# A change to a kernel

A Trainium2 kernel in Tile. Each change is traced through the code before it is run; then its result is given, and at the end why.

## The inputs

From the reference program:

~~~python
D_MODEL = 1024
BATCH = 1
SEQ = 512
DEPTH = 1
D_MIX = D_MODEL
D_ATTN = D_MIX // 2
D_SSM = D_MIX - D_ATTN
ATTN_HEADS = 4
ATTN_QK_DIM = D_ATTN // (2 * ATTN_HEADS)
ATTN_V_DIM = D_ATTN // ATTN_HEADS
SSM_GROUP_WIDTH = 16
SSM_GROUPS = D_SSM // SSM_GROUP_WIDTH
SSM_STATE = 64
D_IN_PROJ = 3 * D_ATTN + D_SSM
N_EXPERTS = 32
TOP_K = 4
D_FF = D_MODEL
SWIGLU_LIMIT = 7.0
SWIGLU_ALPHA = 1.702
Q_BLOCK = 128
MOE_BLOCK = 128
RMS_EPS = 1e-6
DT_MIN = 1e-3
DT_MAX = 1e-1
MASK_VALUE = -1e30
kernel_name = 'hybrid_diffattn_s5_moe_block'
~~~

The reference program's inputs, by name, type and shape:

~~~text
x: float32 [1, 512, 1024]
c: float32 [1, 1024]
w_ada: float32 [1, 1024, 6144]
b_ada: float32 [1, 6144]
norm1_g: float32 [1, 1024]
w_in: float32 [1, 1024, 2048]
lq1: float32 [1, 64]
lk1: float32 [1, 64]
lq2: float32 [1, 64]
lk2: float32 [1, 64]
subln_g: float32 [1, 128]
ssm_a_re: float32 [1, 32, 64]
ssm_a_im: float32 [1, 32, 64]
ssm_log_dt: float32 [1, 32]
ssm_b_re: float32 [1, 32, 64, 16]
ssm_b_im: float32 [1, 32, 64, 16]
ssm_c_re: float32 [1, 32, 16, 64]
ssm_c_im: float32 [1, 32, 16, 64]
ssm_d: float32 [1, 512]
w_glu: float32 [1, 512, 512]
b_glu: float32 [1, 512]
w_out: float32 [1, 1024, 1024]
norm2_g: float32 [1, 1024]
w_router: float32 [1, 1024, 32]
b_router: float32 [1, 32]
w1: float32 [1, 32, 1024, 2048]
b1: float32 [1, 32, 2048]
w2: float32 [1, 32, 1024, 1024]
b2: float32 [1, 32, 1024]
final_g: float32 [1024]
~~~

## The kernel

This version passes the check below. Parts that the changes do not touch are left out, as marked.

~~~python
import math
from contextlib import ExitStack
import concourse.bass as bass
import concourse.tile as tile
from concourse import mybir
from concourse._compat import with_exitstack
F32 = mybir.dt.float32
F32R = mybir.dt.float32r
BF16 = mybir.dt.bfloat16
I32 = mybir.dt.int32
U32 = mybir.dt.uint32
AF = mybir.ActivationFunctionType
OP = mybir.AluOpType
AX = mybir.AxisListType
DRAM = bass.MemoryType.DRAM
PSUM = bass.MemoryType.PSUM
P = 128
D = 1024
KT = 8
S = 512
NT = 4
H = 4
G = 32
GP = 16
CW = 16
T = 8
J = 64
NE = 32
EPS = 1e-6
SWIGLU_LIMIT = 7.0
NHEAVY = 13
NRAW = 7
AHEAD = 3
LAMBDA_INIT = 0.8 - 0.6 * math.exp(-0.3 * 0)
RND = 12582912.0
TWO_PI = 2.0 * math.pi
PI_A = 6.28125
PI_B = float.fromhex('0x1.fb5p-10')
PI_C = TWO_PI - PI_A - PI_B
@with_exitstack
def decoder_block_kernel(ctx: ExitStack, tc: tile.TileContext, A, out):
    nc = tc.nc
    V, ACT, PE, POOL, SP = nc.vector, nc.scalar, nc.tensor, nc.gpsimd, nc.sync
    cst = ctx.enter_context(tc.tile_pool(name="cst", bufs=1))
    ring = ctx.enter_context(tc.tile_pool(name="ring", bufs=1, reuse_waits="tile"))
    drm = ctx.enter_context(tc.tile_pool(name="drm", bufs=1, space=DRAM))
    def raw_tile():
        return ring.tile([P, 2048], F32, name="raw", tag="raw", bufs=4)
    ident = cst.tile([P, P], F32, name="ident")
    ones = cst.tile([P, P], F32, name="ones")
    V.memset(ones, 1.0)
    h2_d = drm.tile([S, D], F32, name="h2_d")
    x1_d = drm.tile([S, D], F32, name="x1_d")
    mod_d = drm.tile([4, D], F32, name="mod_d")
    pre_ctx = ExitStack()
    pre = pre_ctx.enter_context(tc.tile_pool(name="pre", bufs=1))
    att_ctx = ExitStack()
    att = att_ctx.enter_context(tc.tile_pool(name="att", bufs=1, side="right"))
    pp_ctx = ExitStack()
    pp = pp_ctx.enter_context(tc.tile_pool(name="pp", bufs=1, space=PSUM))
    turn_hl = dict(A=-1, B=0)
    def split_tile(t, dt=F32R):
        return ring.tile([P, 2048], dt, name="h" + t, tag="h" + t, bufs=dict(A=3, B=3)[t])
    def hl_tile(t, dt=F32R):
        turn_hl[t] = (turn_hl[t] + 1) % 4
        n = dict(A=3, B=3)[t]
        if turn_hl[t] < n:
            return split_tile(t, dt)
        return pre.tile([P, 2048], dt, name="hl" + t, tag="hl" + t, bufs=4 - n)
    def ps_mm():
        return pp.tile([P, 512], F32, name="mm", tag="mm", bufs=2)
    def ps_tp():
        return pp.tile([P, 512], F32, name="tp", tag="tp", bufs=2)
    def ps_sa():
        return pp.tile([P, 512], F32, name="sa", tag="sa", bufs=3)
    def ps_gv():
        return pp.tile([P, 512], F32, name="gv", tag="gv", bufs=1)
    def t2():
        return att.tile([P, 512], F32, name="t2", tag="T2", bufs=4)
    def t4(*shape):
        return pre.tile([P] + list(shape or (D,)), F32, name="t4", tag="T4", bufs=3)
    def tt(o, a, b, op):
        V.tensor_tensor(o, a, b, op=op)
    def small(name):
        return att.tile([P, GP], F32, name=name)
    def cmul(orr, oi, ar, ai, br, bi, t1):
        tt(t1, ai, bi, OP.mult)
        tt(orr, ar, br, OP.mult)
        tt(orr, orr, t1, OP.subtract)
        tt(t1, ai, br, OP.mult)
        tt(oi, ar, bi, OP.mult)
        tt(oi, oi, t1, OP.add)
    jp = att.tile([P, P], I32, name="jp", tag="T2", bufs=4)
    POOL.iota(jp, pattern=[[1, P]], base=0, channel_multiplier=-1)
    qT = att.tile([P, H, S], F32, name="qT")
    kTt = att.tile([P, H, S], F32, name="kTt")
    vt = att.tile([P, NT, 512], F32, name="vt")
    V.tensor_scalar(ident, jp, 0.0, None, op0=OP.is_equal)
    identb = att.tile([P, P], BF16, name="identb")
    V.tensor_copy(identb, ident)
    maskb = att.tile([P, P], BF16, name="maskb")
    V.tensor_scalar(maskb, jp, 0.0, -1e30, op0=OP.is_gt, op1=OP.mult)
    vec = pre.tile([32, P], F32, name="vec", tag="ga", bufs=1)
    ACT.dma_start(vec[0:8], A['c'].rearrange("o (k p) -> (o k) p", p=P))
    xts = []
    for t2_ in range(2):
        xt = pre.tile([P, 2, D], F32, name="xt", tag="xt", bufs=2)
# ... lines 108 to 111 left out
    vec2 = att.tile([41, P], F32, name="vec2", tag="T2", bufs=4)
    ldt = pre.tile([GP, 2], F32, name="ldt")
# ... lines 114 to 118 left out
    vg = att.tile([4, P], F32, name="vg", tag="T2", bufs=4)
# ... lines 120 to 122 left out
    bt = att.tile([P, 2, GP, CW], F32, name="bt", tag="T2", bufs=4)
    ctt = att.tile([P, 2, GP, CW], F32, name="ctt")
# ... lines 125 to 128 left out
    col = pre.tile([P, 32], F32, name="col")
    V.tensor_copy(col, pv[:, 0:32])
    c_col, n1_col, bsh, bsc = col[:, 0:8], col[:, 8:16], col[:, 16:24], col[:, 24:32]
    cs = pre.tile([P, KT], F32, name="cs")
    ACT.activation(cs, c_col, AF.Tanh, scale=0.5)
    V.scalar_tensor_tensor(cs, cs, 1.0, c_col, op0=OP.add, op1=OP.mult)
    V.tensor_scalar(cs, cs, 0.5, None, op0=OP.mult)
    csz = att.tile([P, KT, 32], F32, name="csz")
    POOL.memset(csz, 0.0)
    V.tensor_copy(csz[:, :, 0], cs)
    V.tensor_scalar(bsc, bsc, 1.0, None, op0=OP.add)
# ... lines 140 to 142 left out
    col2 = pre.tile([P, 41], F32, name="col2")
    V.tensor_copy(col2, pv2[:, 0:41])
    are, aim, bglu_col, sub_col, dsk = col2[:, 0:16], col2[:, 16:32], col2[:, 32:36], col2[:, 36:37], col2[:, 37:41]
    hbg = pre.tile([P, 4], F32, name="hbg")
    V.tensor_scalar(hbg, bglu_col, 0.5, None, op0=OP.mult)
    sub08 = pre.tile([P, 1], F32, name="sub08")
    V.tensor_scalar(sub08, sub_col, 1.0 - LAMBDA_INIT, None, op0=OP.mult)
    mhalf = pre.tile([P, 4], F32, name="mhalf")
    V.memset(mhalf, -0.5)
    edt = pre.tile([GP, 2], F32, name="edt")
    ACT.activation(edt, ldt, AF.Exp)
    dtb = pre.tile([GP, 2, 64], F32, name="dtb", tag="ga", bufs=1)
# ... lines 155 to 159 left out
    ss = pre.tile([P, NT], F32, name="ss")
    rstd = pre.tile([P, NT], F32, name="rstd")
# ... lines 162 to 183 left out
    u_d = drm.tile([4, T, P, J], F32, name="u_d")
    def proj_T(weights, evac):
        wh, wl = weights
        for f in range(2):
            ps = ps_mm()
            for k in range(KT):
                a, b = wh[:, k, f * P:(f + 1) * P], wl[:, k, f * P:(f + 1) * P]
                PE.matmul(ps, a, hh[:, k], start=(k == 0), stop=False)
                PE.matmul(ps, a, hl[:, k], start=False, stop=False)
                PE.matmul(ps, b, hh[:, k], start=False, stop=(k == KT - 1))
            evac(f, ps)
    hh = pre.tile([P, KT, S], F32R, name="hh", tag="hh")
    hl = pre.tile([P, KT, S], F32R, name="hl", tag="hlo")
    ab = pre.tile([P, 2, KT], F32, name="ab")
    psu = [ps_gv()] + [ps_sa() for _ in range(3)]
    def modulation(kp):
# ... lines 200 to 210 left out
        ga = pre.tile([P, 2, 256], F32, name="ga", tag="T4", bufs=3)
# ... lines 212 to 219 left out
    def feature_rows(k):
        if k % 2 == 0:
            hf2[0] = t4(2, 512)
        pt = ps_tp()
        for t in range(NT):
            PE.transpose(pt[:, t * P:(t + 1) * P], xts[t][:, k * P:(k + 1) * P], ident)
        hf = hf2[0][:, k % 2]
        ACT.activation(hf, pt, AF.Identity, scale=ab[:, 0, k:k + 1], bias=ab[:, 1, k:k + 1])
        ACT.activation(hh[:, k], hf, AF.Copy)
        V.tensor_tensor(hl[:, k], hf, hh[:, k].bitcast(F32), op=OP.subtract)
    def features(k):
        for f in range(4):
            fs_ = slice((f % 2) * P, (f % 2 + 1) * P)
            a, b = uw[f // 2][0][:, k, fs_], uw[f // 2][1][:, k, fs_]
            PE.matmul(psu[f], a, hh[:, k], start=(k == 0), stop=False)
            PE.matmul(psu[f], a, hl[:, k], start=False, stop=False)
            PE.matmul(psu[f], b, hh[:, k], start=False, stop=(k == KT - 1))
# ... lines 237 to 242 left out
    V.tensor_scalar(kk, kk, RND, None, op0=OP.subtract)
# ... lines 244 to 252 left out
    pw = pre.tile([P, 2, T, GP], F32, name="pw", tag="pw", bufs=1)
    tmp = pre.tile([P, 4, GP], F32, name="tmp", tag="tmp", bufs=1)
# ... lines 255 to 258 left out
    def cpow(o, n, a, b):
        bc = (lambda z: pw[:, z, b:b + 1].to_broadcast([P, n, GP]))
        cmul(pw[:, 0, o:o + n], pw[:, 1, o:o + n], pw[:, 0, a:a + n], pw[:, 1, a:a + n],
             bc(0), bc(1), tmp[:, 0:n])
# ... lines 263 to 269 left out
    un = pre.tile([P, 2, 2, GP], F32, name="un", tag="un", bufs=1)
# ... lines 271 to 289 left out
    bb = att.tile([P, 2, GP, CW], F32, name="bb")
    t16 = t2()[:, 0:256].rearrange("p (g c) -> p g c", c=CW)
    def bro(x):
        return x[:, :, None].to_broadcast([P, GP, CW])
    cmul(bb[:, 0], bb[:, 1], bt[:, 0], bt[:, 1], bro(fr), bro(fi), t16)
    bb1 = att.tile([P, 2, GP, CW], F32, name="bb1", tag="T2", bufs=4)
# ... lines 296 to 334 left out
    pwr = pre.tile([P, 2, T, GP], F32, name="pwr", tag="ga", bufs=1)
    for i in range(T):
        V.tensor_copy(pwr[:, :, i], pw[:, :, T - 1 - i])
    FT = [hl_tile("B", F32) for _ in range(2)]
# ... lines 339 to 350 left out
    ut = pre.tile([P, G, J], F32, name="ut", tag="xt", bufs=2)
# ... lines 352 to 354 left out
    def U(g):
        return ut[:, g]
    for i, n in enumerate(('ssm_c_re', 'ssm_c_im')):
        ct = pre.tile([P, 4, 2, 64], F32, name="ct", tag="T4", bufs=3)
# ... lines 359 to 370 left out
    lq = att.tile([1, 4, 64], F32, name="lq", tag="T2", bufs=4)
    for i, n in enumerate(('lq1', 'lk1', 'lq2', 'lk2')):
        POOL.dma_start(lq[:, i], A[n])
    lp = att.tile([1, 2, 64], F32, name="lp", tag="T2", bufs=4)
    V.tensor_tensor(lp, lq[:, 0::2], lq[:, 1::2], op=OP.mult)
    ls = pre.tile([1, 2], F32, name="ls")
    V.tensor_reduce(ls, lp, axis=AX.X, op=OP.add)
# ... lines 378 to 383 left out
    nlam = pre.tile([P, 1], F32, name="nlam")
    V.tensor_copy(nlam, pl[:, 0:1])
    sx = hl_tile("B", F32).rearrange("p (z g j) -> p z g j", z=2, j=J)
    st = pre.tile([P, 2, GP, J], F32, name="st", tag="T8", bufs=1)
# ... lines 388 to 415 left out
    def mod_rows(b2):
# ... lines 417 to 430 left out
        mrow = att.tile([P, 512], F32, name="mrow", tag="T2", bufs=4)
        POOL.memset(mrow, 0.0)
        POOL.dma_start(mrow[0:P:32], A['b_ada'][:, c0:c0 + 2 * D].rearrange("o (j n) -> (o j) n", n=512))
        V.tensor_tensor(mrow, mrow, ps, op=OP.add)
        SP.dma_start(mod_d[2 * b2:2 * b2 + 2].rearrange("b (j n) -> (b j) n", n=512), mrow[0:P:32])
    def ev_q(half):
        return lambda f, ps: ACT.activation(qT[:, 2 * half + f], ps, AF.Copy, scale=0.125)
    def ev_k(half):
        return lambda f, ps: ACT.activation(kTt[:, 2 * half + f], ps, AF.Copy)
    def proj_v(half):
        wh, wl = proj_weights(1024 + 256 * half)
        for t in range(NT):
            ps = ps_mm()
            ts = slice(t * P, (t + 1) * P)
            for k in range(KT):
                PE.matmul(ps[:, 0:256], hh[:, k, ts], wh[:, k], start=(k == 0), stop=False)
                PE.matmul(ps[:, 0:256], hh[:, k, ts], wl[:, k], start=False, stop=False)
                PE.matmul(ps[:, 0:256], hl[:, k, ts], wh[:, k], start=False, stop=(k == KT - 1))
            ACT.activation(vt[:, t, 256 * half:256 * (half + 1)], ps[:, 0:256], AF.Copy)
    later_rows = [mod_rows(0), mod_rows(1)]
    def some_rows(n):
        for _ in range(n):
            if later_rows and next(later_rows[0], 0) == 0:
                later_rows.pop(0)
    wr = pre.tile([P, KT, NE], F32, name="wr", tag="pw", bufs=1)
    ACT.dma_start(wr, A['w_router'][0].rearrange("(k p) n -> p k n", p=P))
    br = pre.tile([1, NE], F32, name="br")
    ACT.dma_start(br, A['b_router'])
    mask = cst.tile([P, NT, NE], BF16, name="mask")
    Gt = cst.tile([P, NT, NE], F32, name="Gt")
    wo = A['w_out'][0].rearrange("(k p) n -> p k n", p=P)
    WOH, WOL = [], []
# ... lines 463 to 477 left out
    def attend(i, h, pr, sm2):
        nk = (i + 1) * P
        qs = slice(i * P, (i + 1) * P)
        mx = pre.tile([P, 4], F32, name="mx", tag="mx", bufs=3)
# ... lines 482 to 499 left out
        aT = t2()
        ACT.activation(aT[:, 0:nk], pt[:, 0:nk], AF.Copy)
        return aT
    def attend_pair(i, half, prs, sm4):
        nk = (i + 1) * P
        qs = slice(i * P, (i + 1) * P)
        mx = pre.tile([P, 4], F32, name="mx", tag="mx", bufs=3)
        ra = pre.tile([P, 4], F32, name="ra", tag="mx", bufs=3)
# ... lines 508 to 529 left out
        aT = t2().rearrange("p (h k) -> p h k", h=2)
        ACT.activation(aT[:, :, 0:nk], pt[:, :, 0:nk], AF.Copy)
        return [aT[:, f] for f in range(2)]
    def attend_tile(i, half):
        sm4 = pre.tile([P, 2, 2], F32, name="sm4", tag="sm4", bufs=3)
        hs = slice(2 * half, 2 * half + 2)
        pav = ps_gv()[:, 0:256]
        pr2 = hl_tile("A", F32) if i < 2 else pre.tile([P, 2048], F32, name="pr", tag="xt", bufs=2)
# ... lines 538 to 546 left out
        so = pre.tile([P, 2], F32, name="so", tag="so", bufs=2)
        ro = pre.tile([P, 2], F32, name="ro", tag="ro", bufs=2)
# ... lines 549 to 567 left out
    def split_first():
        for h in range(2):
            ACT.activation(mh[:, h], qT[:, h], AF.Copy)
            V.tensor_tensor(ml[:, h], qT[:, h], mh[:, h].bitcast(F32), op=OP.subtract)
    def out_tile(t):
        ts = slice(t * P, (t + 1) * P)
        xh_ = pre.tile([P, 2 * D], F32, name="xh", tag="xt", bufs=2)
# ... lines 575 to 577 left out
        pss = [ps_sa(), ps_sa()] if t % 2 else [ps_mm(), ps_mm()]
# ... lines 579 to 587 left out
        s2 = pre.tile([P, 2], F32, name="s2", tag="s2", bufs=2)
# ... lines 589 to 595 left out
        r2 = pre.tile([P, 2], F32, name="r2", tag="r2", bufs=2)
# ... lines 597 to 604 left out
    def route(t, xh_, r2):
# ... lines 606 to 614 left out
        lg = pre.tile([P, 5, NE], F32, name="lg", tag="ga", bufs=1)
        m8 = pre.tile([P, 16], F32, name="m8", tag="m8", bufs=2)
# ... lines 617 to 631 left out
    imp_d = drm.tile([P, 512], F32, name="imp_d")
    M = []
    def impulse_first():
        M.extend(hl_tile("B", F32) for _ in range(2))
# ... lines 636 to 639 left out
        bbp = pre.tile([P, 2, GP, 32], F32, name="bbp", tag="T4", bufs=3)
# ... lines 641 to 643 left out
        dd = pre.tile([P, 5, CW], F32, name="dd", tag="ga", bufs=1)
# ... lines 645 to 657 left out
        p4 = ps.rearrange("p (q n) -> p q n", q=4)
# ... lines 659 to 667 left out
    y_d = drm.tile([4, T, P, J], F32, name="y_d")
# ... lines 669 to 693 left out
        V.tensor_scalar(sg, sg, 0.5, 0.5, op0=OP.mult, op1=OP.add)
# ... lines 695 to 701 left out
    mh = pre.tile([P, KT, S], F32R, name="mh", tag="hh")
    ml = pre.tile([P, KT, S], F32R, name="ml", tag="hlo")
    proj_T(wq0, ev_q(0))
    proj_T(proj_weights(768), ev_k(1))
    EE = [hl_tile("B", F32) for _ in range(2)]
# ... lines 707 to 731 left out
    zt = pre.tile([P, 4, 512], F32, name="zt", tag="T8", bufs=1)
# ... lines 733 to 747 left out
    more = ctx.enter_context(tc.tile_pool(name="more", bufs=1, side="right"))
# ... lines 749 to 753 left out
    def weight_tile():
        if turn[0] < 0:
            return loop_weights()
        turn[0] += 1
        if (turn[0] - 1) % NRAW >= NRAW - 4:
            return raw_tile()
        return more.tile([P, 2048], F32, name="raw2", tag="raw2", bufs=NRAW - 4)
    def load(eidx, c):
        w = weight_tile()
        SP.dma_start(w, w1r[eidx, c] if c < 8 else w2r[eidx, c - 8])
        return w
    early = {c: load(0, c) for c in range(7)}
    wi = more.tile([P, 256], I32, name="wi", tag="gg", bufs=1)
    POOL.iota(wi, pattern=[[1, 256]], base=0, channel_multiplier=-1)
    tri = more.tile([P, 256], BF16, name="tri")
    V.tensor_scalar(tri, wi, 0.0, None, op0=OP.is_ge)
    iot = more.tile([P, 512], F32, name="iot")
    POOL.iota(iot, pattern=[[1, 512]], base=0, channel_multiplier=0, allow_small_or_imprecise_dtypes=True)
    io1 = iot[:, None, 1:P + 1]
    io2, io128 = (iot[:, None, i:i + 64].to_broadcast([P, 2, 64]) for i in (1, 129))
    pcol = more.tile([P, NT], F32, name="pcol")
    POOL.iota(pcol, pattern=[[P, NT]], base=0, channel_multiplier=1, allow_small_or_imprecise_dtypes=True)
    ecol = more.tile([P, 2], F32, name="ecol")
    for i in range(4):
        V.tensor_scalar(ecol[32 * i:32 * i + 32, 0:1], pcol[32 * i:32 * i + 32, 0:1], -32.0 * i, None, op0=OP.add)
    is0 = more.tile([P, 1], F32, name="is0")
    V.tensor_scalar(is0, ecol[:, 0:1], 0.0, None, op0=OP.is_equal)
    selrow = {}
    for light in (False, True):
        sr_ = more.tile([P, P], F32, name="selrow%d" % light)
        V.memset(sr_, 1.0)
        if light:
            V.memset(sr_[0:64, 64:128], 0.0)
            V.memset(sr_[64:128, 0:64], 0.0)
        selrow[light] = sr_
    b1r = more.tile([P, D], F32, name="b1r", tag="gg", bufs=1)
# ... lines 790 to 793 left out
    b1t = more.tile([P, D], F32R, name="b1t")
    ACT.activation(b1t, b1r, AF.Copy)
    for u in range(2):
        o = 64 * u + 32
        V.tensor_tensor(b1t[o:o + 32], b1r[o:o + 32], b1t[o:o + 32].bitcast(F32), op=OP.subtract)
    rt = pre.tile([24, P], F32, name="rt", tag="ga", bufs=1)
    for i, v in enumerate((mod_d[2:3], A['norm2_g'], mod_d[1:2])):
# ... lines 801 to 803 left out
    rtc = pre.tile([P, 3, KT], F32, name="rtc", tag="un", bufs=1)
# ... lines 805 to 807 left out
    for k in range(KT):
        PE.matmul(pbr[:, 0:NE], rtc[:, 2, k:k + 1].to_broadcast([P, P]), wr[:, k], start=(k == 0), stop=False)
    PE.matmul(pbr[:, 0:NE], ones[0:1, :], br, start=False, stop=True)
    br2 = pre.tile([P, NE], F32, name="br2", tag="tmp", bufs=1)
    V.tensor_copy(br2, pbr[:, 0:NE])
    V.tensor_tensor(wr, wr, rtc[:, 0, :, None].to_broadcast([P, KT, NE]), op=OP.mult)
    g1b = pre.tile([P, D], F32, name="g1b", tag="T4", bufs=3)
    SP.dma_start(g1b, mod_d[0:1].to_broadcast([P, D]))
    rows = pre.tile([P, 2, D], F32, name="rows", tag="T8", bufs=1)
    gs2, sh2 = rows[:, 0], rows[:, 1]
    SP.dma_start(sh2, mod_d[1:2].to_broadcast([P, D]))
    SP.dma_start(gs2, A['norm2_g'].to_broadcast([P, D]))
    sc2 = t4()
    SP.dma_start(sc2, mod_d[2:3].to_broadcast([P, D]))
    V.scalar_tensor_tensor(gs2, sc2, 1.0, gs2, op0=OP.add, op1=OP.mult)
    halves = {}
    def split(w):
        if id(w) in halves:
            return halves.pop(id(w))
        wh, wl = split_tile("A"), split_tile("B")
        ACT.activation(wh, w, AF.Copy)
        V.tensor_tensor(wl, w, wh.bitcast(F32), op=OP.subtract)
        return wh, wl
    tiles = []
# ... lines 832 to 837 left out
    mp = ctx.enter_context(tc.tile_pool(name="mp", bufs=1, space=PSUM, reuse_waits="tile"))
    def ps_g():
        if turn[0] < 0:
            return ps_m()
        return mp.tile([P, 512], F32, name="pg", tag="pg", bufs=6)
    def ps_m():
        return mp.tile([P, 512], F32, name="pm", tag="pm", bufs=2)
    tb0 = more.tile([P, NT, 4], F32R, name="tb0")
    V.tensor_copy(tb0[:, :, 2:4], pcol[:, :, None].to_broadcast([P, NT, 2]))
    mo = None
    def slots_of(oh, light, posc, pat, tab, width, pool):
        for t in range(NT):
            V.tensor_scalar(oh[:, t].rearrange("p (a q) -> p a q", a=2 if light else 1), pat, posc(t), None,
                            op0=OP.is_equal)
        pm = ps_m()
        for t in range(NT):
            PE.matmul(pm[:, 0:width], oh[:, t], tab[:, t], start=(t == 0), stop=(t == NT - 1))
        ms = pool.tile([P, 66], F32, name="ms", tag="ms", bufs=2 if pool is mo else 1)
        V.tensor_copy(ms[:, 0:width], pm[:, 0:width])
        tid = pool.tile([P, 1], U32, name="tid", tag="tid", bufs=2 if pool is mo else 1)
        V.tensor_copy(tid, ms[:, width - 2:width - 1])
        return ms, tid
    pc = ps_m()
    first_t = more.tile([P, D], F32R, name="first_t", tag="gg", bufs=1)
    oh0 = first_t[:, 0:512].rearrange("p (t q) -> p t q", t=NT)
    pos_t = first_t[:, 512:640].rearrange("p (t e) -> p t e", t=NT)
    first_ms = more.tile([P, 4], F32, name="first_ms")
    first_id = more.tile([P, 1], U32, name="first_id")
    pm = ps_m()
    pmg = ps_g()
    for t in range(NT):
# ... lines 869 to 871 left out
        V.tensor_tensor(pos_t[:, t], pc[:, t * NE:(t + 1) * NE], mask[:, t], op=OP.mult)
        V.tensor_scalar(oh0[:, t].rearrange("p (a q) -> p a q", a=2), io2, pos_t[:, t, 0:1].bitcast(F32), None, op0=OP.is_equal)
        PE.matmul(pm[:, 0:2], oh0[:, t], tb0[:, t, 2:4], start=(t == 0), stop=(t == NT - 1))
    V.tensor_copy(first_id, pm[:, 0:1])
    V.tensor_copy(first_ms[:, 2:4], pm[:, 0:2])
    ACT.activation(tb0[:, :, 0:1], Gt[:, :, 0:1], AF.Copy)
    V.tensor_tensor(tb0[:, :, 1:2], Gt[:, :, 0:1], tb0[:, :, 0:1].bitcast(F32), op=OP.subtract)
    for t in range(NT):
        PE.matmul(pmg[:, 0:2], oh0[:, t], tb0[:, t, 0:2], start=(t == 0), stop=(t == NT - 1))
    V.tensor_copy(first_ms[:, 0:2], pmg[:, 0:2])
    def first_gate(ms, g):
        V.tensor_tensor(g, ms[:, 0:1], ms[:, 1:2], op=OP.add)
    pre_ctx.close()
    mo = ctx.enter_context(tc.tile_pool(name="mo", bufs=1, reuse_waits="tile"))
    acc = mo.tile([P, NT, D], F32, name="acc")
# ... lines 887 to 889 left out
    def prepare(light, posc, ghi, selc, pat, tab, width, found=None):
        B = Block()
        B.light = light
        z = "l" if light else "h"
        B.meta = meta = mo.tile([P, 4], F32, name="meta", tag="meta" + z, bufs=3)
        if found is None:
            found = slots_of(mo.tile([P, NT, P], F32R, name="oh", tag="oh", bufs=1), light, posc, pat, tab, width, mo)
        ms, tid = found
        n = 64 if light else P
        B.units = {}
        xg = mo.tile([P, D], F32, name="xg", tag="xg", bufs=2)
        POOL.indirect_dma_start(out=xg[0:n], out_offset=None, in_=h2_d[:, :],
                                in_offset=bass.IndirectOffsetOnAxis(ap=tid[0:n, :1], axis=0))
        B.gate = meta[:, 0:1]
        ghi(ms, B.gate)
        V.tensor_copy(meta[:, 1:2], ms[:, width - 2:width - 1])
        B.xg, B.n, B.selc = xg, n, selc
        return B
    def rows_of(B):
        z, n = ("l", 2) if B.light else ("h", 1)
        B.oT = mo.tile([P, 512], F32R, name="oT", tag="oT" + z, bufs=n)
        V.tensor_scalar(B.oT, iot, B.meta[:, 1:2], None, op0=OP.is_equal)
    def prepare2(B):
        light, xg, n, selc = B.light, B.xg, B.n, B.selc
        sel = mo.tile([P, P], F32R, name="sel", tag="sel%d" % light, bufs=2)
        V.tensor_scalar(sel, selrow[light], selc, None, op0=OP.mult)
        B.sel = sel
        if light:
            xT = mo.tile([P, KT, 64], F32, name="xTl", tag="xTl", bufs=2)
            B.aT = mo.tile([P, KT, 64], F32, name="aTl", tag="aTl", bufs=2)
            pt = ps_m()
            for k in range(KT):
                PE.transpose(pt[:, k * 64:(k + 1) * 64], xg[0:64, k * P:(k + 1) * P], ident[0:64, 0:64])
            ACT.activation(xT, pt.rearrange("p (k q) -> p k q", q=64), AF.Copy)
        else:
            xT = mo.tile([P, 2, KT, P], F32R, name="xT", tag="xT", bufs=1)
            B.aT = mo.tile([P, 2, KT, P], F32R, name="aT", tag="aT", bufs=1)
            for hf in range(2):
                pt = ps_m()
                for k in range(4):
                    kk_ = 4 * hf + k
                    PE.transpose(pt[:, k * P:(k + 1) * P], xg[:, kk_ * P:(kk_ + 1) * P], ident)
                pv4 = pt.rearrange("p (k q) -> p k q", q=P)
                ks = slice(4 * hf, 4 * hf + 4)
                ACT.activation(xT[:, 0, ks], pv4, AF.Copy)
                V.tensor_tensor(xT[:, 1, ks], pv4, xT[:, 0, ks].bitcast(F32), op=OP.subtract)
        B.xT = xT
        return B
    class Stream:
        last = None
        def __init__(self):
            self.first = True
        def matmul(self, *args, **kw):
            ins = PE.matmul(*args, **kw)
            if Stream.last is not None and self.first:
                tc.add_manual_dep(ins.ins, Stream.last.ins.name,
                                  mybir.DependencyInfo(mybir.DependencyClass.NoSync, mybir.DependencyReason.DATA),
                                  reason="the order of the chunks")
            self.first = False
            Stream.last = ins
            return ins
    def up_heavy(B, k, wh, wl, pss):
        ST = Stream()
        if k == 0:
            for u in range(2):
                us = slice(64 * u, 64 * u + 64)
                for half in range(2):
                    PE.matmul(pss[2 * u + half], B.sel[us], b1t[us, half * 512:(half + 1) * 512],
                              start=True, stop=False)
        for n in range(4):
            ns = slice(n * 512, (n + 1) * 512)
# ... lines 961 to 964 left out
    def up_light(B, k, w, pss):
        ST = Stream()
        if k == 0:
            for half in range(2):
                PE.matmul(pss[half], B.sel, b1t[:, half * 512:(half + 1) * 512], start=True, stop=False)
        for half in range(2):
            for u in range(2):
                o = u * D + half * 512
                ST.matmul(pss[half][64 * u:64 * u + 64], B.xT[:, k], w[:, o:o + 512],
                          start=False, stop=(k == KT - 1))
    def down_heavy(B, j, wh, wl, pss):
        ST = Stream()
        for i in range(2):
            k = 2 * j + i
            for n in range(2):
                ns = slice(i * D + n * 512, i * D + (n + 1) * 512)
                ST.matmul(pss[n], B.aT[:, 0, k], wh[:, ns], start=(k == 0), stop=False)
                ST.matmul(pss[n], B.aT[:, 0, k], wl[:, ns], start=False, stop=False)
            for n in range(2):
                ns = slice(i * D + n * 512, i * D + (n + 1) * 512)
                ST.matmul(pss[n], B.aT[:, 1, k], wh[:, ns], start=False, stop=(k == KT - 1))
    def down_light(B, j, w, pss):
        ST = Stream()
        for i in range(2):
            k = 2 * j + i
            for n in range(2):
                B.last = ST.matmul(pss[0][64 * n:64 * n + 64], B.aT[:, k], w[:, i * D + n * 512:i * D + (n + 1) * 512],
                                   start=(k == 0), stop=(k == KT - 1))
    def am_tile(name):
        return mo.tile([P, 512], F32, name=name, tag="am", bufs=4)
    def unit(gate_p, up_p, gm, um, res):
        V.tensor_scalar(gm, gate_p, SWIGLU_LIMIT, None, op0=OP.min)
        V.tensor_scalar(um, up_p, SWIGLU_LIMIT, -SWIGLU_LIMIT, op0=OP.min, op1=OP.max)
        ACT.activation(gm, gm, AF.Gelu_apprx_sigmoid)
        V.scalar_tensor_tensor(res, um, 1.0, gm, op0=OP.add, op1=OP.mult)
    def by_partition(t, k):
        return t.rearrange("s (j p i) -> s j i p", j=2, i=2)[:, k // 2, k % 2]
    def act_heavy(B, half, gate_p, up_p):
        gm, um = am_tile("gm"), am_tile("um")
        unit(gate_p, up_p, gm, um, um)
        B.units[half] = um
    def turn_heavy(B, half):
        pt = ps_m()
        for k in range(4):
            PE.transpose(pt[:, k * P:(k + 1) * P], by_partition(B.units[half], k), ident)
        u4 = pt.rearrange("p (k q) -> p k q", q=P)
        fs = slice(4 * half, 4 * half + 4)
        hi, lo = B.aT[:, 0, fs, :], B.aT[:, 1, fs, :]
        ACT.activation(hi, u4, AF.Copy)
        V.tensor_tensor(lo, u4, hi.bitcast(F32), op=OP.subtract)
    def leave_light(B, pss):
        for half in range(2):
            B.units[half] = gu = am_tile("gu")
            ACT.activation(gu, pss[half], AF.Copy)
    def act_light(B, half):
        pt = ps_m()
        for k in range(4):
            PE.transpose(pt[:, k * P:(k + 1) * P], by_partition(B.units[half], k), ident)
        p4 = pt.rearrange("p (k u q) -> p u k q", u=2, q=64)
        gm, um = (am_tile(z)[:, 0:256].rearrange("p (k q) -> p k q", q=64) for z in ("gm", "um"))
        unit(p4[:, 0], p4[:, 1], gm, um, B.aT[:, 4 * half:4 * half + 4])
    mask4 = mo.tile([P, NT, 4, NE], BF16, name="mask4", tag="am", bufs=4)
    for t in range(NT):
        ACT.activation(mask4[:, t], mask[:, t, None].to_broadcast([P, 4, NE]), AF.Copy)
    pt_ = ps_m()
    for t in range(NT):
        PE.matmul(pt_[:, 0:2], mask4[:, t].rearrange("p a e -> p (a e)"), tri[:, 128:130],
                  start=(t == 0), stop=(t == NT - 1))
    first = prepare(True, None, first_gate, is0, io2, tb0, 4, (first_ms, first_id))
    for t in range(1, NT):
        tc.keep_in_program_order(POOL.dma_start(acc[:, t], x1_d[t * P:(t + 1) * P]))
    g2l = mo.tile([P, 512], F32, name="g2l")
    for n in range(2):
        tc.keep_in_program_order(POOL.dma_start(g2l[64 * n:64 * n + 64],
                                                mod_d[3:4, n * 512:(n + 1) * 512].to_broadcast([64, 512])))
    V.tensor_copy(ecol[:, 1:2], pt_[:, 0:1])
    key = mo.tile([P, 4], F32, name="key")
    V.tensor_scalar(key[:, 0:1], ecol[:, 1:2], 32.0, 32.0, op0=OP.mult, op1=OP.add)
    V.tensor_tensor(key[:, 0:1], key[:, 0:1], ecol[:, 0:1], op=OP.subtract)
    V.tensor_scalar(key[:, 1:2], ecol[:, 0:1], 0.0, None, op0=OP.is_gt)
    V.tensor_tensor(key[:, 0:1], key[:, 0:1], key[:, 1:2], op=OP.mult)
    pk = ps_m()
    PE.transpose(pk[:, 0:P], key[:, 0:1].to_broadcast([P, P]), ident)
    gtm = mo.tile([P, NE], F32, name="gtm")
    V.tensor_scalar(gtm, pk[:, 0:NE], key[:, 0:1], 0.0, op0=OP.is_gt, op1=OP.add,
                    accum_out=key[:, 2:3])
    perm2 = mo.tile([P, 2, NE], F32, name="perm2")
    V.memset(perm2[0:64], 0.0)
    perm = mo.tile([P, NE], F32, name="perm")
    V.tensor_scalar(perm, iot[:, 0:NE], key[:, 2:3], None, op0=OP.is_equal)
    po = ps_m()
    for i in range(2):
        PE.matmul(po[0:1, i * NE:(i + 1) * NE], ecol[0:32, i:i + 1], perm[0:32], start=True, stop=True)
    orow = mo.tile([1, 2, NE], F32, name="orow")
    V.tensor_copy(orow, po[0:1, 0:64])
    ordi = mo.tile([1, NE], I32, name="ordi")
    V.tensor_copy(ordi, orow[:, 0])
    for i in range(2):
        V.tensor_copy(perm2[32 * i:32 * i + 32, i], perm[32 * i:32 * i + 32])
    prepare2(first)
    pg2 = mo.tile([P, NT, 2, NE], F32, name="pg2", tag="am", bufs=4)
    V.tensor_copy(pg2[:, :, 0], pos_t.bitcast(F32))
    ACT.activation(pg2[:, :, 1], Gt, AF.Copy)
    pgt = ps_m()
    for t in range(NT):
        PE.transpose(pgt[0:64, t * P:(t + 1) * P], pg2[:, t].rearrange("p a e -> p (a e)"), ident)
    pgT = mo.tile([64, 512], F32, name="pgT", tag="am", bufs=4)
    ACT.activation(pgT, pgt[0:64], AF.Copy)
    pr_ = ps_m()
    for t in range(NT):
        PE.matmul(pr_[:, t * 64:(t + 1) * 64], pgT[:, t * P:(t + 1) * P],
                  perm2[0:64].rearrange("p a e -> p (a e)"), start=True, stop=True)
    prv = pr_[:, 0:256].rearrange("p (t a e) -> p a t e", t=NT, a=2)
    posr = mo.tile([P, NT, NE], F32, name="posr")
    V.tensor_copy(posr, prv[:, 0])
    tb = mo.tile([P, NT, 66], F32R, name="tb")
    ACT.activation(tb[:, :, 0:32], prv[:, 1], AF.Copy)
    V.tensor_tensor(tb[:, :, 32:64], prv[:, 1], tb[:, :, 0:32].bitcast(F32), op=OP.subtract)
    V.tensor_copy(tb[:, :, 64:66], pcol[:, :, None].to_broadcast([P, NT, 2]))
    g2b = more.tile([P, D], F32, name="g2b", tag="gg", bufs=1)
    tc.keep_in_program_order(POOL.dma_start(g2b, mod_d[3:4].to_broadcast([P, D])))
    def gates_by_expert():
        GT = mo.tile([32, 512], F32, name="GT", tag="am", bufs=4)
        pgt = ps_m()
        for t in range(NT):
            PE.transpose(pgt[0:32, t * P:(t + 1) * P], Gt[:, t], ident)
        V.tensor_copy(GT, pgt[0:32])
        return GT
    pend = []
    def down_bias(n):
        ns = slice(n * 512, (n + 1) * 512)
        b2r = mo.tile([32, 512], F32, name="b2r", tag="am", bufs=4)
        SP.dma_start(b2r, A['b2'][0, :, ns])
        V.tensor_tensor(b2r, b2r, g2b[0:32, ns], op=OP.mult)
        GT = gates_by_expert()
        for t in range(NT):
            ps = ps_m()
            PE.matmul(ps, GT[:, t * P:(t + 1) * P], b2r, start=True, stop=True)
            V.tensor_tensor(acc[:, t, ns], acc[:, t, ns], ps, op=OP.add)
    def gated(B, pss):
        rows_of(B)
        def rows(ps, g, hi, lo):
            gy = am_tile("gy")
            V.scalar_tensor_tensor(gy, ps, B.gate, g, op0=OP.mult, op1=OP.mult)
            ACT.activation(hi, gy, AF.Copy)
            V.tensor_tensor(lo, gy, hi.bitcast(F32), op=OP.subtract)
        if B.light:
            yy = mo.tile([P, 2, 512], F32R, name="yyl", tag="yyl", bufs=2)
# ... lines 1113 to 1119 left out
        else:
            yy = mo.tile([P, 2, D], F32R, name="yy", tag="yy", bufs=1)
# ... lines 1122 to 1141 left out
    def beyond_block(eidx, B):
        turn[0] -= 1 << 20
        def loaded(c):
            w = split_tile("A", F32)
            half, kp2 = divmod(c, 4)
            if half == 2:
                SP.dma_start(w.rearrange("p (k n) -> p k n", n=D), w2v[eidx, :, 2 * kp2:2 * kp2 + 2, :])
            else:
                for i in range(2):
                    SP.dma_start(w[:, i * D:(i + 1) * D].rearrange("p (u n) -> p u n", u=2),
                                 w1v[eidx, :, 2 * kp2 + i, :, half * 512:(half + 1) * 512])
            return split(w)
        for half in range(3):
            pss = [ps_m(), ps_m()]
            if half < 2:
                for u in range(2):
                    us = slice(64 * u, 64 * u + 64)
                    PE.matmul(pss[u], B.sel[us], b1t[us, half * 512:(half + 1) * 512], start=True, stop=False)
            x = B.xT if half < 2 else B.aT
            for kp2 in range(4):
                wh, wl = loaded(4 * half + kp2)
                for i in range(2):
                    k = 2 * kp2 + i
                    for n in range(2):
                        ns = slice(i * D + n * 512, i * D + (n + 1) * 512)
                        PE.matmul(pss[n], x[:, 0, k], wh[:, ns], start=(half == 2 and k == 0), stop=False)
                        PE.matmul(pss[n], x[:, 0, k], wl[:, ns], start=False, stop=False)
                    for n in range(2):
                        ns = slice(i * D + n * 512, i * D + (n + 1) * 512)
                        PE.matmul(pss[n], x[:, 1, k], wh[:, ns], start=False, stop=(k == KT - 1))
            if half == 2:
                gated(B, pss)
                break
            gm, um = am_tile("gm"), am_tile("um")
            unit(pss[0], pss[1], gm, um, um)
            pt = ps_m()
            for k in range(4):
                PE.transpose(pt[:, k * P:(k + 1) * P], um[:, k * P:(k + 1) * P], ident)
            u4 = pt.rearrange("p (k q) -> p k q", q=P)
            fs = slice(4 * half, 4 * half + 4)
            ACT.activation(B.aT[:, 0, fs], u4, AF.Copy)
            V.tensor_tensor(B.aT[:, 1, fs], u4, B.aT[:, 0, fs].bitcast(F32), op=OP.subtract)
        turn[0] += 1 << 20
    def rank_block(r, light, pat):
        def ghi(ms, g):
            V.tensor_tensor(g, ms[:, r:r + 1], ms[:, 32 + r:33 + r], op=OP.add)
        return prepare(light, lambda t: posr[:, t, r:r + 1], ghi, perm[:, r:r + 1], pat, tb, 66)
    ov = {}
    def beyond_tables():
        caps = mo.tile([1, 2, NE], F32, name="caps")
        V.memset(caps[:, 0], 64.0)
        V.memset(caps[:, 0, 0:NHEAVY], 128.0)
        V.memset(caps[:, 0, 0:1], 192.0)
        V.tensor_tensor(caps[:, 1], orow[:, 1], caps[:, 0], op=OP.subtract)
        orw = mo.tile([1, 4, NE], F32, name="orw")
        V.tensor_scalar(orw[:, 3], caps[:, 1], 0.0, None, op0=OP.is_gt)
        for i in (128.0, 256.0, 384.0):
            V.scalar_tensor_tensor(orw[:, 3], caps[:, 1], i, orw[:, 3], op0=OP.is_gt, op1=OP.add)
        V.tensor_tensor_scan(orw[:, 0], ones[0:1, 0:NE], orw[:, 3], 0.0, op0=OP.mult, op1=OP.add)
        V.tensor_tensor(orw[:, 1], orw[:, 0], orw[:, 3], op=OP.subtract)
        V.scalar_tensor_tensor(orw[:, 1], orw[:, 1], -128.0, caps[:, 0], op0=OP.mult, op1=OP.add)
        V.tensor_copy(orw[:, 2], orow[:, 0])
        nblk = mo.tile([1, 1], I32, name="nblk")
        V.tensor_copy(nblk, orw[:, 0, NE - 1:NE])
        pb = ps_m()
        PE.matmul(pb[:, 0:96], ones[0:1, :], orw[:, 0:3].rearrange("o a r -> o (a r)"), start=True, stop=True)
        cmpm = mo.tile([P, NE], F32, name="cmpm")
        blk = mo.tile([P, 3], F32, name="blk")
        V.tensor_scalar(cmpm, pb[:, 0:32], pcol[:, 0:1], 0.0, op0=OP.is_le, op1=OP.add, accum_out=blk[:, 0:1])
        V.tensor_scalar(cmpm, iot[:, 0:NE], blk[:, 0:1], None, op0=OP.is_equal)
        cm2 = mo.tile([P, NE], F32, name="cm2")
        for z in range(2):
            V.scalar_tensor_tensor(cm2, pb[:, 32 + 32 * z:64 + 32 * z], 1.0, cmpm, op0=OP.mult, op1=OP.mult,
                                   accum_out=blk[:, 1 + z:2 + z])
        V.scalar_tensor_tensor(blk[:, 1:2], pcol[:, 0:1], 128.0, blk[:, 1:2], op0=OP.mult, op1=OP.add)
        tab = mo.tile([P, 3, NE], F32, name="tab")
        pt_ = ps_m()
        for z in range(3):
            PE.transpose(pt_[:, z * P:(z + 1) * P], blk[:, z:z + 1].to_broadcast([P, P]), ident)
        V.tensor_copy(tab, pt_[:, 0:384].rearrange("p (z b) -> p z b", z=3)[:, :, 0:NE])
        eblk = mo.tile([1, NE], I32, name="eblk")
        V.tensor_copy(eblk, tab[0:1, 2])
        ov.update(nblk=nblk, eblk=eblk, tab=tab)
    def beyond(after):
        for i, t in enumerate((3, 2, 0, 1)):
            scatter(t, i == NT - 1)
        nblk, eblk, tab = ov['nblk'], ov['eblk'], ov['tab']
        alone[0] = 0
        with tc.issue_after(after.ins):
            nb = nc.values_load(nblk[0:1, 0:1], min_val=0, max_val=NE)
        with tc.For_i(0, nb, 1) as it:
            eo = SP.value_load(eblk[0:1, bass.ds(it, 1)], min_val=0, max_val=NE - 1)
            cur = mo.tile([P, 2], F32, name="cur")
            V.tensor_copy(cur, tab[:, 0:2, bass.ds(it, 1)].rearrange("p z o -> p (z o)"))
            ohr = mo.tile([P, NE], F32, name="ohr")
            V.tensor_scalar(ohr, iot[:, 0:NE], cur[:, 0:1], None, op0=OP.is_equal)
            pc4 = mo.tile([P, NT, NE], F32, name="pc4", tag="am", bufs=4)
            V.tensor_tensor(pc4, posr, ohr[:, None].to_broadcast([P, NT, NE]), op=OP.mult)
            pcs = mo.tile([P, NT], F32, name="pcs")
            V.tensor_reduce(pcs, pc4, axis=AX.X, op=OP.add)
            V.tensor_scalar(pcs, pcs, cur[:, 1:2], None, op0=OP.subtract)
            pe64 = mo.tile([P, NE + 1], F32, name="pe64")
            V.scalar_tensor_tensor(pe64[:, 0:NE], perm, 1.0, ohr, op0=OP.mult, op1=OP.mult,
                                   accum_out=pe64[:, NE:NE + 1])
            def gdyn(ms, g):
                mm2 = mo.tile([P, 3, NE], F32, name="mm2")
                for z in range(2):
                    V.tensor_tensor(mm2[:, z], ms[:, 32 * z:32 * z + 32], ohr, op=OP.mult)
                V.scalar_tensor_tensor(mm2[:, 2], mm2[:, 0], 1.0, mm2[:, 1], op0=OP.mult, op1=OP.add, accum_out=g)
            bo = prepare(False, lambda t: pcs[:, t:t + 1], gdyn, pe64[:, NE:NE + 1], io1, tb, 66)
            prepare2(bo)
            beyond_block(eo, bo)
            for t in range(NT):
                scatter(t, t == NT - 1)
# ... lines 1256 to 1261 left out
    def expert_id(r):
        if r not in eids:
            eids[r] = 0 if r == 31 else SP.value_load(ordi[0:1, r:r + 1], min_val=0, max_val=NE - 1)
        return eids[r]
# ... lines 1266 to 1270 left out
    def chunk(r, c):
        while len(weights) <= place[r, c]:
            z = chunks[len(weights)]
            weights.append(load(expert_id(z[0]), z[1]))
        return weights[place[r, c]]
    def split_ahead(r, c):
        w = chunk(r, c)
        if id(w) not in halves:
            halves[id(w)] = split(w)
    def next_pair(n):
        return pairs[n + 1] if n + 1 < len(pairs) else (None, None)
    def block_of(r):
        return rank_block(r, r >= NHEAVY, io2 if r >= NHEAVY else io1)
    def down_last(n, rl, L):
        nh = next_pair(n)[0]
        gl = [ps_g()]
        for c in range(8, 12):
            down_light(L, c - 8, chunk(rl, c), gl)
            if nh is not None and nh < NHEAVY and c >= 9:
                split_ahead(nh, c - 9)
        return gl
    def first_pair(B):
        (rb, rl), (nh, nl) = pairs[0], pairs[1]
        nxt = {}
        for r in (rb, rl):
# ... lines 1296 to 1305 left out
            if r == rb:
# ... lines 1307 to 1311 left out
                B = nxt['b']
# ... lines 1313 to 1398 left out
    fgb = mo.tile([P, D], F32, name="fgb", tag="aT", bufs=1)
    SP.dma_start(fgb, bass.AP(tensor=A['final_g'].tensor, offset=A['final_g'].offset, ap=[[0, P], [1, D]]))
    nhalf = mo.tile([P, 1], F32, name="nhalf")
    V.memset(nhalf, -0.5)
    (B, yy), = pend
    def final_sums(t, with_acc):
        ps = [ps_g(), ps_g()] if with_acc else [ps_m(), ps_m()]
        if with_acc:
            for n in range(2):
                tc.keep_in_program_order(
                    PE.matmul(ps[n], ident, acc[:, t, n * 512:(n + 1) * 512], start=True, stop=False))
        return ps
    def final_rows(t, ps, with_acc):
        ts = slice(t * P, (t + 1) * P)
        for n in range(2):
            PE.matmul(ps[n], B.oT[:, ts], yy[:, n], start=not with_acc, stop=True)
        if with_acc:
            return ps
        for n in range(2):
            ns = slice(n * 512, (n + 1) * 512)
            V.tensor_tensor(acc[:, t, ns], acc[:, t, ns], ps[n], op=OP.add)
        return [acc[:, t, 0:512], acc[:, t, 512:1024]]
    rows, scale = {}, {}
    def final_norm(t):
        sq = mo.tile([P, D], F32, name="sq", tag="xg", bufs=2)
        fs_ = mo.tile([P, 3], F32, name="fs", tag="fs", bufs=4)
        if t < 2:
            ACT.activation(sq, acc[:, t], AF.Square, accum_out=fs_[:, 0:1])
        else:
            for n in range(2):
                ACT.activation(sq[:, n * 512:(n + 1) * 512], rows[t][n], AF.Square, accum_out=fs_[:, n:n + 1])
            V.tensor_tensor(fs_[:, 0:1], fs_[:, 0:1], fs_[:, 1:2], op=OP.add)
        V.tensor_scalar(fs_[:, 0:1], fs_[:, 0:1], 1.0 / D, EPS, op0=OP.mult, op1=OP.add)
        POOL.tensor_tensor(fs_[:, 2:3], fs_[:, 0:1], nhalf, op=OP.pow)
        scale[t] = fs_[:, 2:3]
    def final_out(t):
        ts = slice(t * P, (t + 1) * P)
        for n in range(2):
            ns = slice(n * 512, (n + 1) * 512)
            V.scalar_tensor_tensor(acc[:, t, ns], rows[t][n], scale[t], fgb[:, ns], op0=OP.mult, op1=OP.mult)
            (SP, ACT)[n].dma_start(out[0, ts, ns], acc[:, t, ns])
# ... lines 1440 to 1446 left out
_INS = ['x', 'c', 'w_ada', 'b_ada', 'norm1_g', 'w_in', 'lq1', 'lk1', 'lq2', 'lk2', 'subln_g',
# ... lines 1448 to 1450 left out
def kernel(**inputs):
# ... lines 1452 to 1456 left out
    for name in _INS:
        a = np.ascontiguousarray(inputs[name])
        arrays[f"in_{name}_dram"] = a
        aps[name] = nc.dram_tensor(f"in_{name}_dram", a.shape, mybir.dt.from_np(a.dtype),
                                   kind="ExternalInput").ap()
    out = nc.dram_tensor("out_0_dram", (1, S, D), F32, kind="ExternalOutput").ap()
# ... lines 1463 to 1467 left out
~~~

## The check

Each version is built for the chip and then run in the instruction-level simulator with its race detector on. The run must end, and the outputs must be finite and agree with the reference within bounds. A version can fail by a data race, a semaphore race, a deadlock, NaN or inf, wrong values, a read of memory that it has not written, or a refusal by the build. The simulator fills memory that was never written with NaN and refuses most reads of bytes that still belong to an earlier tile. Tile gives a tile its slot at its first write; tiles of one tag take their slots in the order in which the code first writes them, while other ready work may be reordered; a deadlock over slots is found when the kernel is built.

## Change 1, to the kernel above

~~~diff
--- before.py
+++ after.py
@@ -776,16 +776,6 @@
     ecol = more.tile([P, 2], F32, name="ecol")
     for i in range(4):
         V.tensor_scalar(ecol[32 * i:32 * i + 32, 0:1], pcol[32 * i:32 * i + 32, 0:1], -32.0 * i, None, op0=OP.add)
-    is0 = more.tile([P, 1], F32, name="is0")
-    V.tensor_scalar(is0, ecol[:, 0:1], 0.0, None, op0=OP.is_equal)
-    selrow = {}
-    for light in (False, True):
-        sr_ = more.tile([P, P], F32, name="selrow%d" % light)
-        V.memset(sr_, 1.0)
-        if light:
-            V.memset(sr_[0:64, 64:128], 0.0)
-            V.memset(sr_[64:128, 0:64], 0.0)
-        selrow[light] = sr_
     b1r = more.tile([P, D], F32, name="b1r", tag="gg", bufs=1)
     for u in range(2):
         for a in range(2):
@@ -887,9 +877,9 @@
     SP.dma_start(acc[:, 0], x1_d[0:P])
     class Block:
         pass
-    def prepare(light, posc, ghi, selc, pat, tab, width, found=None):
+    def prepare(r, light, posc, ghi, selc, pat, tab, width, found=None):
         B = Block()
-        B.light = light
+        B.rank, B.light = r, light
         z = "l" if light else "h"
         B.meta = meta = mo.tile([P, 4], F32, name="meta", tag="meta" + z, bufs=3)
         if found is None:
@@ -911,9 +901,6 @@
         V.tensor_scalar(B.oT, iot, B.meta[:, 1:2], None, op0=OP.is_equal)
     def prepare2(B):
         light, xg, n, selc = B.light, B.xg, B.n, B.selc
-        sel = mo.tile([P, P], F32R, name="sel", tag="sel%d" % light, bufs=2)
-        V.tensor_scalar(sel, selrow[light], selc, None, op0=OP.mult)
-        B.sel = sel
         if light:
             xT = mo.tile([P, KT, 64], F32, name="xTl", tag="xTl", bufs=2)
             B.aT = mo.tile([P, KT, 64], F32, name="aTl", tag="aTl", bufs=2)
@@ -922,6 +909,8 @@
                 PE.transpose(pt[:, k * 64:(k + 1) * 64], xg[0:64, k * P:(k + 1) * P], ident[0:64, 0:64])
             ACT.activation(xT, pt.rearrange("p (k q) -> p k q", q=64), AF.Copy)
         else:
+            B.sel = mo.tile([P, P], F32R, name="sel", tag="sel", bufs=2)
+            V.tensor_scalar(B.sel, ones, selc, None, op0=OP.mult)
             xT = mo.tile([P, 2, KT, P], F32R, name="xT", tag="xT", bufs=1)
             B.aT = mo.tile([P, 2, KT, P], F32R, name="aT", tag="aT", bufs=1)
             for hf in range(2):
@@ -964,14 +953,11 @@
             ST.matmul(pss[n], B.xT[:, 1, k], wh[:, n * 512:(n + 1) * 512], start=False, stop=(k == KT - 1))
     def up_light(B, k, w, pss):
         ST = Stream()
-        if k == 0:
-            for half in range(2):
-                PE.matmul(pss[half], B.sel, b1t[:, half * 512:(half + 1) * 512], start=True, stop=False)
         for half in range(2):
             for u in range(2):
                 o = u * D + half * 512
                 ST.matmul(pss[half][64 * u:64 * u + 64], B.xT[:, k], w[:, o:o + 512],
-                          start=False, stop=(k == KT - 1))
+                          start=(k == 0), stop=(k == KT - 1))
     def down_heavy(B, j, wh, wl, pss):
         ST = Stream()
         for i in range(2):
@@ -1021,8 +1007,9 @@
         for k in range(4):
             PE.transpose(pt[:, k * P:(k + 1) * P], by_partition(B.units[half], k), ident)
         p4 = pt.rearrange("p (k u q) -> p u k q", u=2, q=64)
-        gm, um = (am_tile(z)[:, 0:256].rearrange("p (k q) -> p k q", q=64) for z in ("gm", "um"))
-        unit(p4[:, 0], p4[:, 1], gm, um, B.aT[:, 4 * half:4 * half + 4])
+        gb = am_tile("gb").rearrange("p (u k q) -> p u k q", u=2, q=64)
+        V.tensor_tensor(gb, p4, bT[:, :, half, :, B.rank:B.rank + 1].to_broadcast([P, 2, 4, 64]), op=OP.add)
+        unit(gb[:, 0], gb[:, 1], gb[:, 0], gb[:, 1], B.aT[:, 4 * half:4 * half + 4])
     mask4 = mo.tile([P, NT, 4, NE], BF16, name="mask4", tag="am", bufs=4)
     for t in range(NT):
         ACT.activation(mask4[:, t], mask[:, t, None].to_broadcast([P, 4, NE]), AF.Copy)
@@ -1030,7 +1017,7 @@
     for t in range(NT):
         PE.matmul(pt_[:, 0:2], mask4[:, t].rearrange("p a e -> p (a e)"), tri[:, 128:130],
                   start=(t == 0), stop=(t == NT - 1))
-    first = prepare(True, None, first_gate, is0, io2, tb0, 4, (first_ms, first_id))
+    first = prepare(31, True, None, first_gate, None, io2, tb0, 4, (first_ms, first_id))
     for t in range(1, NT):
         tc.keep_in_program_order(POOL.dma_start(acc[:, t], x1_d[t * P:(t + 1) * P]))
     g2l = mo.tile([P, 512], F32, name="g2l")
@@ -1052,6 +1039,17 @@
     V.memset(perm2[0:64], 0.0)
     perm = mo.tile([P, NE], F32, name="perm")
     V.tensor_scalar(perm, iot[:, 0:NE], key[:, 2:3], None, op0=OP.is_equal)
+    permr = mo.tile([P, NE], F32R, name="permr")
+    V.tensor_copy(permr, perm)
+    bT = mo.tile([P, 2, 2, 4, NE], F32, name="bT")
+    pb_ = ps_m()
+    for u in range(2):
+        bu = b1t[64 * u:64 * u + 64].rearrange("e (h j p i) -> e h j i p", h=2, j=2, i=2)
+        for h in range(2):
+            for k in range(4):
+                o = (8 * u + 4 * h + k) * NE
+                PE.matmul(pb_[:, o:o + NE], bu[:, h, k // 2, k % 2], permr[64 * u:64 * u + 64], start=True, stop=True)
+    ACT.activation(bT.rearrange("p u h k r -> p (u h k r)"), pb_, AF.Copy)
     po = ps_m()
     for i in range(2):
         PE.matmul(po[0:1, i * NE:(i + 1) * NE], ecol[0:32, i:i + 1], perm[0:32], start=True, stop=True)
@@ -1185,7 +1183,7 @@
     def rank_block(r, light, pat):
         def ghi(ms, g):
             V.tensor_tensor(g, ms[:, r:r + 1], ms[:, 32 + r:33 + r], op=OP.add)
-        return prepare(light, lambda t: posr[:, t, r:r + 1], ghi, perm[:, r:r + 1], pat, tb, 66)
+        return prepare(r, light, lambda t: posr[:, t, r:r + 1], ghi, perm[:, r:r + 1], pat, tb, 66)
     ov = {}
     def beyond_tables():
         caps = mo.tile([1, 2, NE], F32, name="caps")
@@ -1248,7 +1246,7 @@
                 for z in range(2):
                     V.tensor_tensor(mm2[:, z], ms[:, 32 * z:32 * z + 32], ohr, op=OP.mult)
                 V.scalar_tensor_tensor(mm2[:, 2], mm2[:, 0], 1.0, mm2[:, 1], op0=OP.mult, op1=OP.add, accum_out=g)
-            bo = prepare(False, lambda t: pcs[:, t:t + 1], gdyn, pe64[:, NE:NE + 1], io1, tb, 66)
+            bo = prepare(None, False, lambda t: pcs[:, t:t + 1], gdyn, pe64[:, NE:NE + 1], io1, tb, 66)
             prepare2(bo)
             beyond_block(eo, bo)
             for t in range(NT):
~~~

### Trace

1. The diff, hunk by hunk.
- Hunk 1 removes `is0` and both `selrow` tiles from pool `more`, with their VectorE writes.
- Hunk 2 gives `prepare` an argument `r`, kept as `B.rank`.
- Hunks 3 and 4 remove the light `sel`. The heavy `B.sel` becomes `ones * selc`, tag "sel", bufs=2.
- Hunk 5 drops the bias matmul of `up_light`. Its four matmuls now carry `start=(k == 0)`.
- Hunk 6 makes `act_light` add `bT` to `p4` into one tile `gb` of tag "am", and runs `unit` in place.
- Hunk 7 passes rank 31 and `selc=None` for `first`.
- Hunk 8 adds `permr` (F32R), `bT` [P,2,2,4,32] and 16 matmuls into one tile `pb_` of tag "pm", then one ScalarE copy.
- Hunks 9 and 10 pass `r` and `None` to `prepare`.

2. Removed names. Among the printed lines `is0` was read only in the call for `first`, and `selrow` only in `prepare2`. `B.sel` remains in `up_heavy` and `beyond_block`, both heavy. `selrow[False]` was memset to 1.0 over [P,P], and `ones` holds the same, written at the top by `V.memset(ones, 1.0)`. The bodies of `pair` and `first_pair` are partly left out.

3. Accumulation flags in `up_light`. At k=0 and half=0, u=0 writes partitions 0..63 of `pss[0]`, and u=1 writes partitions 64..127 of the same bank. Does the second `start=True` clear the bits of the first group? The Trainium skill, "PSUM — Partial Sum Buffer", states that the clearing covers the bank only on the 32-partition quadrants that the matmul writes. So u=0 clears quadrants 0 and 1, and u=1 clears quadrants 2 and 3. At k=3 both groups add, and k=7 stops them. Both contract over 128 partitions of `B.xT[:, k]`, so they are column tiles of one row tile. The groups are independent.

4. Rank of `first`. `key` for expert e is `(32*count + 32 - e) * (e > 0)`. Expert 0 gets key 0. Every other expert gets at least 32 - 31 = 1. The rank counts larger keys, so expert 0 has rank 31. This agrees with `eids[r] = 0 if r == 31`. Column 31 of `perm` is therefore the one-hot that `is0` gave, repeated every 32 partitions as `ecol[:, 0]` is.

5. Values in `bT`. `bu` splits the 1024 columns as h=2, j=2, i=2, which leaves p = 128. Slice `bu[:, h, k // 2, k % 2]` picks column h*512 + j*256 + 2p + i. `by_partition` on a 512-column half picks j*256 + 2p + i with the same j and i, so feature orders agree. The contraction runs over 64 rows. Rows `64u+32..64u+63` hold the low part, from `V.tensor_tensor(b1t[o:o + 32], ...)`, and `perm` repeats on both 32-row groups, so high and low are summed. The fill of `b1r` is partly left out. Offset `o = (8u + 4h + k) * 32` gives 0 for the first trip, 224 for u=0, h=1, k=3, 256 for u=1, h=0, k=0, and 480 for the last. All 512 columns are written, in the order "p (u h k r)".

6. Values in `act_light`. `pt` column k*128 + u*64 + q holds slot q of part u, since `pss[half]` rows are 64u + q. `p4` has shape [P,2,4,64]. `bT[:, :, half, :, rank:rank+1]` has shape [P,2,4,1] and broadcasts over q. The add has one PSUM input and three free dims. `unit` then rewrites `gb[:, 0]` and `gb[:, 1]` each with output equal to input, no partial overlap. `bT` is written once in hunk 8, before `prepare2(first)` and so before any `act_light`. The 0/1 values of `permr` are exact in float32r. The arithmetic matches the old bias path.

7. Slots and space. Tag "am" now takes one tile in `act_light` where it took two, so pressure falls. `pb_` takes one of the two "pm" slots. The previous "pm" tiles are `pt_`, last read by `V.tensor_copy(ecol[:, 1:2], pt_[:, 0:1])`, and `pk`, last read by the `gtm` instruction. Neither read depends on `pb_`. `po` and the `pt` of `prepare2(first)` follow, and `pb_` is freed by the ScalarE copy, which needs only the 16 matmuls. No cycle forms. Per partition, `bT` adds 2048 bytes and `permr` 128, while `selrow` frees 1024 and the light `sel` tag 1024. The net growth is near 100 bytes.

8. Neighbours on TensorE in hunk 8. For u=0 the operands are `b1t[0:64]` and `permr[0:64]`, which start at partition 0. For u=1 they are `b1t[64:128]` and `permr[64:128]`, which start at partition 64. The Trainium skill, "TensorE: Matmul & The Clock Gate", states that the row position of a matmul's tile follows the start partition of its operands, and that matmuls in different row groups run at the same time. So trips 0 to 7 are one row tile and trips 8 to 15 are another. Each output has 128 columns of stationary data, so each writes partitions 0..127 of `pb_`, all four quadrants. `pb_` is [P,512] fp32, 2 KiB, one bank.

9. Is trip 8 ordered after trip 7? Trip 7 writes columns 224..255 and trip 8 writes columns 256..287 of that bank. The columns are disjoint, so no data dependency links them, and the diff adds no wait or other instruction between them. They stand next to each other on the TensorE queue, with only queue order. The PSUM page named in step 3 states that different row tiles must not access one bank at the same time, that software must synchronize them, and that such a pair on one bank and quadrant raises the collision error at four or more fp32 columns. Here each has 32 columns. Queue order fixes start and end order, not the absence of overlap. By contrast `up_heavy` sends each `us` to its own tile `pss[2 * u + half]`, and `beyond_block` to `pss[u]`, so each row tile has its own bank there. Hunk 8 puts both in one bank. The conflict stands on every schedule.

10. Operand legality in hunk 8. The stationary slice has a column step of 2 elements in float32r, and the moving operand has 32 contiguous columns. The Trainium skill does not say whether a stepped float32r stationary operand is refused. That stays an open and smaller risk at build time. The repeated `start=True` clears only bits, and each trip is a whole group, so the data of earlier trips survives.

11. Weighing. Steps 2 to 7 close: names, flags, rank, layout, slots and space hold. Step 10 leaves a possible refusal that the printed lines do not establish. Step 9 finds two row tiles writing the one bank `pb_` back to back, at trips 7 and 8, with nothing but queue order between them. That fault is met early in the expert phase, before any use of `bT`. The forecast is a PSUM bank conflict reported as a data race, with a build refusal as the second candidate.

Verdict before the run: it fails with a data race (chance of passing: 17 in 100).

### Result

The version failed with a data race.

~~~text
PsumBankConflict: PSUM bank conflict (core 0): PE WRITE(pm_2812) and the earlier PE WRITE(pm_2812) both use PSUM bank 0, partitions 0-31, and nothing orders them: the earlier instruction is PE instruction #1419 and engine PE is only synchronized with PE instructions through #1411. PSUM collision: two Tensor Engine matmuls from different row tiles (stationary operands at SBUF partitions 0 and 64, tiling mode 64x128) write the same PSUM bank quadrant (partitions 0-127 and 0-127) without ordering. The PE array runs different row tiles of one tiling mode concurrently; on trn2 this is NRT error 1004 (PSUM_COLLISION) at 4 or more fp32 columns per matmul and silently wrong sums at 1-2 columns.
Prior Instruction I-2820 :  PE Matmult out=[dt.float32@pm_2812_set+224:[[512, 128], [1, 32]]] in=[dt.float32r@permr_2809_set:[[32, 64], [1, 32]], dt.float32r@b1t_2265_set+769:[[1024, 64], [2, 128]]] start_tensor_calc=True stop_tensor_calc=True tile_size=(64, 128) tile_position=(0, 0) 
Current Instruction I-2821 :  PE Matmult out=[dt.float32@pm_2812_set+256:[[512, 128], [1, 32]]] in=[dt.float32r@permr_2809_set+2048:[[32, 64], [1, 32]], dt.float32r@b1t_2265_set+65536:[[1024, 64], [2, 128]]] start_tensor_calc=True stop_tensor_calc=True tile_size=(64, 128) tile_position=(64, 0) 
~~~

## Trying a fix

Step 9 found this fault. I-2820, ending at `+224` from partition 0, is its trip 7; I-2821, at `+256` from partition 64, is its trip 8; `pm_2812` is `pb_`. The repair must give each row tile its own bank, as `up_heavy` does.

~~~diff
--- before.py
+++ after.py
@@ -1043,12 +1043,12 @@
     V.tensor_copy(permr, perm)
     bT = mo.tile([P, 2, 2, 4, NE], F32, name="bT")
-    pb_ = ps_m()
     for u in range(2):
+        pb_ = ps_m()
         bu = b1t[64 * u:64 * u + 64].rearrange("e (h j p i) -> e h j i p", h=2, j=2, i=2)
         for h in range(2):
             for k in range(4):
-                o = (8 * u + 4 * h + k) * NE
+                o = (4 * h + k) * NE
                 PE.matmul(pb_[:, o:o + NE], bu[:, h, k // 2, k % 2], permr[64 * u:64 * u + 64], start=True, stop=True)
-    ACT.activation(bT.rearrange("p u h k r -> p (u h k r)"), pb_, AF.Copy)
+        ACT.activation(bT[:, u].rearrange("p h k r -> p (h k r)"), pb_[:, 0:256], AF.Copy)
     po = ps_m()
     for i in range(2):
~~~

Each `u` now fills columns 0..255 of its own "pm" tile, and live tiles never share a bank. The two take both "pm" slots; `po` waits only for a ScalarE copy, which needs eight matmuls, so no cycle forms. `bT` keeps its layout and SBUF space is unchanged. A second fault, in the new light bias path or a left-out line, could still show, but steps 3 to 6 make that the smaller risk. Chance of passing: 86 in 100.

The patched version passed the check.

The run confirms the cause: with one "pm" tile per `u`, the version passes, though it was not run on a chip. The patch cures the fault, because the two row tiles no longer share a bank, and it keeps all that the change set out to do. It gives up an overlap: `po` now waits for the first ScalarE copy, where the failing version left it the other slot. The printed lines show no second place to mend. Two sentences above need correcting: the output of I-2820 starts at `+224` and ends at column 255, and a bank for each row tile is not the only repair, since a wait that keeps the two row tiles apart would also satisfy the rule.

## Why change 1 failed

The rule is on the PSUM page that step 3 names: different row tiles may not write one bank and quadrant at once, and software must keep them apart. Before the change, these lines had no such pair: `up_light` contracted its bias over all 128 partitions, and `up_heavy` used `pss[2 * u + half]`. By that page a chip would be harmed: 32 columns is above the 4 at which error 1004 was measured (not run on a chip).

The trace in hindsight. Steps 8 and 9 decided it, and both hold. Step 7's byte counts recompute: 2048 + 128 added, 1024 + 1024 freed, a net of 128 less the small tile `is0`, which step 7 leaves out.

Step 10's doubt is settled for the build: the float32r slice `bu[:, h, k // 2, k % 2]`, with its column step of 2, was accepted and stands in the patched version. That version's pass also bears out steps 3 to 6, in the simulator only. Step 2 rested on the left-out parts of `pair` and `first_pair`, step 5 on the left-out part of the fill of `b1r`; both said so.

To carry over. When a change packs several matmuls with a contraction under 128 into one PSUM tile, list each one's operand start partition: where it differs (here 0 and 64) in one tiling mode (here 64x128) and the outputs share a bank and quadrant, disjoint columns and queue order do not protect them, and each row tile needs its own PSUM tile, or a wait or an explicit drain that keeps it apart from the other row tile's matmuls.
